# A change to a kernel

A Trainium2 kernel in raw Bass. Each change is traced through the code before it is run; then its result is given, and at the end why.

## The inputs

From the reference program:

~~~python
D_MODEL = 2048
BATCH = 1
SEQ = 256
DEPTH = 1
MIX_WIDTH = D_MODEL
RWKV_WIDTH = MIX_WIDTH // 2
RWKV_HEAD = 64
RWKV_HEADS = RWKV_WIDTH // RWKV_HEAD
DECAY_LORA = 64
AAA_LORA = 64
GATE_LORA = 160
RWKV_LN_EPS = 64e-5
ATT_WIDTH = MIX_WIDTH - RWKV_WIDTH
ATT_HEAD = 128
ATT_HEADS = ATT_WIDTH // ATT_HEAD
ATT_KV_HEADS = 2
IDX_HEADS = 16
IDX_HEAD = 64
TOPK_MAX = 256
Q_BLOCK = 128
ROPE_THETA = 500000.0
N_MEM = 256
CROSS_HEADS = 4
CROSS_HEAD = 128
D_FF = 4 * D_MODEL
NORM_EPS = 1e-5
RWKV_SPLITS = (RWKV_WIDTH, RWKV_WIDTH, RWKV_WIDTH, DECAY_LORA, AAA_LORA, GATE_LORA)
ATT_SPLITS = (ATT_WIDTH, ATT_KV_HEADS * ATT_HEAD, ATT_KV_HEADS * ATT_HEAD,
              IDX_HEADS * IDX_HEAD, IDX_HEAD, IDX_HEADS)
RWKV_COLS = sum(RWKV_SPLITS)
ATT_COLS = sum(ATT_SPLITS)
IN_COLS = RWKV_COLS + ATT_COLS
GRID_W = 64
CTX_LEN = 256
N_MIXERS = 3
N_MOD = 6
EPS = 1e-6
NEG_INF = -1e30
D_FF_2 = 5632
FFN_CONV = 3
CHUNK = 128
A_WIDTH = 2 * D_MODEL
A_GROUPS = 16
NA_HEADS = 16
def setup_inputs(seed=0):
    out = dict(first_inputs(seed))
    for name, value in second_inputs(seed + 1).items():
        if name != "x":
            out[name + "_2"] = value
    return out
def setup_inputs(seed=0):
    import zlib
    import numpy as np
    out = dict(_drawn_inputs(seed))
    spreads = {}
    factors = {'a0': 3.11,
     'k_k': 3.615,
     'lnx_w': 5.928,
     'lnx_b': 6.297,
     'norm_cross': 8.0,
     'norm_mem': 8.0,
     'norm_mlp': 7.546,
     'ffn_conv_b_2': 5.219}
    for name, (base, spread) in spreads.items():
        noise = np.random.default_rng([zlib.crc32(name.encode()), seed]).standard_normal(out[name].shape)
        drawn = base * np.exp(spread * noise) if base else spread * noise
        out[name] = jnp.asarray(drawn.astype(out[name].dtype))
    for name, factor in factors.items():
        out[name] = (out[name] * factor).astype(out[name].dtype)
    return out
~~~

## The kernel

This version passes the check below. Parts that the changes do not touch are left out, as marked.

~~~python
from contextlib import ExitStack
import numpy as np
import concourse.bass as bass
from concourse import mybir
F32 = mybir.dt.float32
F32R = mybir.dt.float32r
I32 = mybir.dt.int32
U8 = mybir.dt.uint8
ALU = mybir.AluOpType
ACT = mybir.ActivationFunctionType
AX_X = mybir.AxisListType.X
P = 128
T = 256
D = 2048
DC = D // P
RW = 1024
RWT = RW // P
# ... lines 18 to 21 left out
RING = 4
SLOT = 1024
# ... lines 24 to 29 left out
ADA_MLP = 128
ADA_UO = 64
ADA_V = 32
# ... lines 33 to 41 left out
NPAR = _n
# ... lines 43 to 49 left out
class Steps:
    def __init__(self, sems, names):
        self.sems, self.names, self.next = sems, names.split(), [0] * len(sems)
    def wait(self, eng, g, i, name):
        eng.wait_ge(self.sems[g], len(self.names) * i + self.names.index(name) + 1)
    def done(self, ins, g, name):
        assert self.names[self.next[g]] == name, (self.names[self.next[g]], name)
        self.next[g] = (self.next[g] + 1) % len(self.names)
        ins.then_inc(self.sems[g], 1)
def make_mixers(nc, at, sem, A, K, e):
    proj, par, col, one, ps, ident, act_in = (e[x] for x in "proj par col one ps ident act_in".split())
    apart, preload = e["apart"], e["preload"]
# ... lines 62 to 78 left out
    W = 9 * K
    OP = OR + 36 * K
# ... lines 81 to 86 left out
    sg = temps("sg", [P, T], OT0 + 4 * K, 6 * K, OP + 4 * K, W)
# ... lines 88 to 142 left out
    SWAPPED = {}
# ... lines 144 to 165 left out
    def sync(sp):
        for g in lanes:
            sp.wait_ge(YD.sems[g], RWKV_ALL)
    def loads(act):
        act.dma_start(blk[:, :, :], A["const"][:, C_BLK1:C_BLK1 + 2, :]).then_inc(mk_in, 16)
        act.dma_start(mk[:, :, :], A["masks"]).then_inc(mk_in, 16)
    def late_loads(act):
        act.dma_start(lwa0[:, :, :, :], A["lora"][0:2].rearrange("n p b c -> p n b c")).then_inc(lw_in, 16)
# ... lines 174 to 182 left out
    def gpsimd(pool):
# ... lines 184 to 195 left out
        pool.dma_start(posi[:, :], A["pos"].to_broadcast([P, T])).then_inc(pos_in, 16)
# ... lines 197 to 201 left out
        evacuated = lambda n: pool.wait_ge(e["evac_done"], 8 + 4 * n)
        def swap_halves(name, tile, last=None):
            if last:
                ID.wait(pool, 0, 0, last)
            g, half, starts = SWAPPED[name][0], 8 if name[0] == "r" else 16, (0, CH) if name[0] == "r" else (0,)
            for a in starts:
                for to, fr in ((a, a + half), (a + half, a)):
                    pool.dma_start(rt[g][to:to + half, :, :], proj[fr:fr + half, tile:tile + 2, 1:TW]).then_inc(swapped[g], 16)
# ... lines 210 to 305 left out
    def scalar(act):
        act.wait_ge(pre_d, 2)
        act.dma_start(lwa1[:, :, :, :], A["lora"][2:8].rearrange("n p b c -> p n b c")).then_inc(lw_in, 16)
# ... lines 309 to 386 left out
        for g in lanes:
            act.wait_ge(YD.sems[g], RWKV_ALL)
        act.dma_start(e["memx"][:, :, :], A["memT"]).then_inc(e["mem_in"], 16)
# ... lines 390 to 441 left out
    def index_vector(dve, n):
        def d(name, ins, chain=False):
# ... lines 444 to 497 left out
        if n == 72:
            dve.wait_ge(mk_in, 32)
            dve.tensor_scalar(omka, col("k_a", 0, RWT), -1.0, 1.0, ALU.mult, ALU.add).then_inc(pre_d, 1)
# ... lines 501 to 520 left out
        def jd(name, ins, chain=False):
# ... lines 522 to 539 left out
    def index_tensor(pe, g, s):
# ... lines 541 to 548 left out
        evacuated = lambda n: pe.wait_ge(e["evac_done"], 8 + 4 * n)
# ... lines 550 to 616 left out
    def pd(dve, i, g, name, ins, chain=False):
# ... lines 618 to 637 left out
    def decay_sum_d(dve, i):
        for g in lanes:
            PA.wait(dve, g, i, "sg")
# ... lines 641 to 652 left out
    def decayed_d(dve, i, which=lanes):
# ... lines 654 to 661 left out
    def grown_d(dve, i, which=lanes):
# ... lines 663 to 675 left out
        def cd(i, g, name, ins, chain=False):
# ... lines 677 to 723 left out
        def yd_(i, g, name, ins, chain=False):
# ... lines 725 to 757 left out
        def hd_(name, ins, chain=False):
# ... lines 759 to 826 left out
    rows = lambda c: slice(CH * c, CH * c + CH)
# ... lines 828 to 871 left out
    def turn_t(pe, i, which=lanes):
# ... lines 873 to 887 left out
    def tensor(pe):
# ... lines 889 to 891 left out
        def chunk_products(i):
            for g in lanes:
# ... lines 894 to 897 left out
                if i == 0 and g:
                    pe.wait_ge(e["evac_done"], e["p_done"])
# ... lines 900 to 1104 left out
            o = ps[:, 4 * (k % 2), :]
            pe.matmul(o[:, 0:P], v(0), pt[k % 2][:, 0, :], start=True, stop=True)
            pe.matmul(o[:, P:T], v(0), pt[k % 2][:, 1, :], start=True, stop=False)
            HT.done(pe.matmul(o[:, P:T], v(1), pt[k % 2][:, 2, :], start=False, stop=True), 0, f"o{k}")
# ... lines 1109 to 1115 stand in the diff
        end += ln
        for t in range(4):
            due.setdefault(max(R, end + 1 + (t * ln) // 8), []).append((g, t))
    assert max(due) < S + R
    for p in range(primed, R):
        split(0, p)
    def body(i, last):
        for p in range(R, S + R):
            if p < S:
                if not (isinstance(i, int) and i == 0 and p < primed):
                    split(i, p)
            elif not last:
# ... lines 1128 to 1133 stand in the diff
                aside(i, p)
        if last and ahead and tail_first:
            for p in range(RING):
                ahead(0, p)
    loop(iters, body)
def looped(eng):
    def loop(iters, body):
        body(0, iters == 1)
        if iters > 2:
            with eng.Fori(1, iters - 1) as i:
                body(i, False)
        if iters > 1:
            body(iters - 1, True)
    return loop
def unrolled(iters, body):
# ... lines 1149 to 1152 left out
def staged(t, *stages):
    for s, f in enumerate(stages):
        if t >= s and f:
            f(t - s)
    if t == 3:
        for q in range(1, len(stages)):
            for s in range(q, len(stages)):
                if stages[s]:
                    stages[s](3 - (s - q))
class Lin:
    def __init__(self, n0, g0, lens, iters):
        self.n0, self.g0, self.lens, self.iters, self.S = n0, g0, lens, iters, sum(lens)
# ... lines 1165 to 1174 left out
def build(nc, A, out):
# ... lines 1176 to 1178 left out
    def sems(names):
        return [sem(x) for x in names.split()]
# ... lines 1181 to 1183 left out
    K = 1024
    def at(name, shape, off, dt=F32, end=None):
        size = 4
        for d in shape[1:]:
            size *= d
        assert off + size <= (room if end is None else end), (name, off, size)
        return nc.alloc_sbuf_tensor_at(name, shape, dt, offset=base + off)
    O_RAW, O_HI, O_LO, O_XN, O_ACT, O_P = 16 * K, 32 * K, 48 * K, 64 * K, 96 * K, 128 * K
    O_KV = O_P + (NT * TW * 4 + 31) // 32 * 32
    O_ADA = O_KV + 8 * K
    O_PAR = O_ADA + 8 * K
    O_TMP = O_PAR + (NPAR * 4 + 31) // 32 * 32
    h = at("h", [P, DC, T], 0)
    raw = at("raw", [P, RING, SLOT], O_RAW)
    whi = at("whi", [P, RING, SLOT], O_HI, F32R)
    wlo = at("wlo", [P, RING, SLOT], O_LO, F32R)
    xn = at("xn", [P, DC, 2 * T], O_XN, F32R)
    act_in = at("act_in", [P, DC, 2 * T], O_ACT, F32R)
    proj = at("proj", [P, NT, TW], O_P)
    kv = at("kv", [P, 8, T], O_KV)
    adaw = at("adaw", [P, 2, SLOT], O_ADA)
    par = at("par", [P, NPAR], O_PAR)
    hl = at("hl", [P, 4, T], O_TMP)
    tt = at("tt", [P, 4, T], O_TMP + 4 * K)
    ss = at("ss", [P, T], O_TMP + 8 * K)
    rstd = at("rstd", [P, T], O_TMP + 9 * K)
# ... lines 1210 to 1219 stand in the diff
    nx = at("nx", [P, 2, T], O_P + 5 * K)
    qx = at("qx", [P, 4, T], O_P + 32 * K)
    vx = at("vx", [P, 4, 2, P], O_P + 36 * K)
# ... lines 1223 to 1232 stand in the diff
    wst = at("wst", [P, 16, P], O_ACT + 24 * K)
    wsr = [at("wsr0", [P, 16, P], O_KV), at("wsr1", [P, 16, P], O_ADA)]
    bsb = at("bsb", [P, 16, P], O_P + 40 * K, end=O_KV)
    ssq = at("ssq", [P, 2, 8], O_TMP + 11 * K + 736)
    scr = at("scr", [P, 16], O_TMP + 11 * K + 800)
    nfg = at("nfg", [P, DC], O_TMP + 11 * K + 928)
    nt = at("nt", [P, 8, 2], O_TMP + 11 * K + 864)
    avs = at("avs", [P, 8, 2], O_PAR + 4 * (COL["spare"]))
    zc = at("zc", [P, 4, T + 2], O_P)
    yc = at("yc", [P, 4, T], O_P + 8 * K)
    fin = at("fin", [P, DC, T], O_P + 16 * K)
    ps = ctx.enter_context(nc.psum_tensor("ps", [P, 8, 512], F32))
    def col(name, j=0, n=1):
        c = COL[name] + j
        return par[:, bass.ds(c, n)] if not isinstance(c, int) else par[:, c:c + n]
    def one(x):
        return x.rearrange("p a c -> p (a c)")
    L, n, g = {}, 0, 0
    for name, it, lens in [("w_in", 6, [8, 8]), ("mix_out", 1, [8] * 4), ("kv", 1, [8, 8]), ("q", 1, [8]),
                           ("o", 1, [2] * 4), ("mlp", 4, [8] * 8), ("a_v", 4, [8, 8]), ("a_uo", 2, [8] * 8),
                           ("ffn", 2, [8] * 12), ("ffn_tail", 1, [8] * 6 + [6] * 4)]:
        L[name] = Lin(n, g, lens, it)
        n += it * sum(lens)
        g += it * len(lens)
    NSLOT = n
    MEM_AT, CROSS_AT = 14, 9
    AHEAD = {"mix_out": "kv", "kv": "q", "q": "o", "o": "mlp", "mlp": "a_v", "a_v": "a_uo", "a_uo": "ffn",
             "ffn": "ffn_tail"}
    FED = ("w_in", "mlp", "a_v", "ffn")
    primed = lambda nm: 2 * RING if nm in FED else RING if nm in AHEAD.values() else 0
    LATE = ("q", "o", "mlp", "a_uo")
    TAIL_FIRST = ("q", "o", "mlp", "a_uo")
    w_landed = [sem(f"w_landed{r}") for r in range(RING)]
    x_in = [sem(f"x_in{q}") for q in range(4)]
# ... lines 1267 to 1279 stand in the diff
    y_done, y_sum, s_done, pads = sems("y_done y_sum s_done pads")
    NORM = {nm: k for k, nm in enumerate(["mix", "mem", "cross", "mlp", "final", "g0", "g1", "out"])}
    SQ, k = {}, 0
    for nm, c in [("mix", 16), ("mem", 16), ("cross", 16), ("mlp", 16), ("final", 32), ("g1", 16),
# ... lines 1284 to 1286 left out
    XP = {nm: 16 * k for k, nm in enumerate(["mix", "mem", "cross", "mlp", "g0", "g1"])}
    HS = {"mix_out": (0, "cross"), "o": (16, "mlp"), "mlp": (32, "final"), "a_uo": (96, "g1"),
          "ffn": (128, "out"), "ffn_tail": (160, "out")}
    SQ_AT = {"mix_out": SQ["cross"][0], "o": SQ["mlp"][0], "mlp": SQ["final"][0], "a_uo": SQ["g1"][0],
             "ffn": SQ["out"][0], "ffn_tail": SQ["out"][0]}
    stat_bank = {nm: L[ph].bank(0, 0) for nm, ph in [("mix", "w_in"),
# ... lines 1293 to 1301 left out
    AI = {"mlp": 0, "a_uo": 64, "ffn": 96, "ffn_tail": 128}
    loaded = []
    def preload(act, func):
        k = len(loaded)
        loaded.append(func)
        act.activation(scr[:, k:k + 1], zero[:, :], func)
    def apart(eng):
        eng.nop(nofuse=True)
    mixer = make_mixers(nc, at, sem, A, K, dict(O_HI=O_HI, O_ACT=O_ACT, O_KV=O_KV, proj=proj, par=par,
                                                col=col, one=one, ps=ps, ident=ident, act_in=act_in,
                                                evac_done=evac_done, apart=apart, preload=preload, memx=memx, mem_in=mem_in, par_in=par_in,
                                                O_HL=O_TMP, O_RAW=O_RAW, O_ADA=O_ADA, xn_ready=xn_ready, sh_done=sh_done,
# ... lines 1314 to 1320 stand in the diff
        if t < 3:
            eng.wait_ge(tile_done, 3 * lin.group(i, g) + t + 1)
        else:
            eng.wait_ge(slot_used, lin.slot(i, lin.ends[g]) + RING)
    XT = Steps([x_t], "s0 s1 s2 s3 pt0 pt1 o0 pt2 o1 pt3 o2 o3")
# ... lines 1326 to 1328 left out
    def cross_scalar(act, split):
        split(0, 0)
        preload(act, ACT.Exp)
        for k in range(6):
# ... lines 1333 to 1337 left out
            if 1 <= k <= 4:
                q = k - 1
                XT.wait(act, 0, 0, f"pt{q}")
                if q >= 2:
                    XT.wait(act, 0, 0, f"o{q - 2}")
# ... lines 1343 to 1346 left out
            if k >= 2:
                q = k - 2
                XT.wait(act, 0, 0, f"o{q}")
# ... lines 1350 to 1352 left out
    def cross_vector(dve, split):
        split(0, 0)
        for k in range(7):
            if k < 4:
                XT.wait(dve, 0, 0, f"s{k}")
# ... lines 1358 to 1405 left out
    v_summed, v_root, v_scaled, w_scaled, mixed, shaped = sems("v_summed v_root v_scaled w_scaled mixed shaped")
# ... lines 1407 to 1410 left out
    def rstd_scalar(act):
        preload(act, ACT.Sqrt)
        act.wait_ge(v_summed, 2)
        act.activation(avs[:, 2, :], avs[:, 1, :], ACT.Sqrt, scale=-2.0).then_inc(v_root, 1)
        act.wait_ge(v_summed, 6)
        act.wait_ge(mix_in, 32)
        for k in range(4):
            w = slice(4 * k, 4 * k + 4)
            act.activation(wsr[0][:, w, :], wst[:, w, :], ACT.Copy, scale=avs[:, 3, 0:1]).then_inc(w_scaled, 1)
# ... lines 1420 to 1447 left out
    def mixing(pe, g, s):
# ... lines 1449 to 1455 left out
        pe.wait_ge(evac_done, 8 + 4 * (uo.g0 + g))
# ... lines 1457 to 1464 left out
    def _(sp):
        for q in range(4):
            sp.dma_start(h[:, 4 * q:4 * q + 4, :], A["xT"][:, 4 * q:4 * q + 4, :]).then_inc(x_in[q], 16)
        def load(n, r):
            sp.wait_ge(lo_done, n + 1)
# ... lines 1470 to 1476 stand in the diff
            with sp.Fori(0, (n1 - n0) // 4) as q:
                for r in range(4):
                    load(n0 + 4 * q + r, r)
        first = L["mix_out"].n0
        stream(0, first)
        mixer["sync"](sp)
        for r in range(RING):
            load(first + r, r)
        sp.wait_ge(mixer["lo"], mixer["lo_all"])
        def stream_with_ada(n0, m0, count):
            with sp.Fori(0, (count - 4) // 4) as q:
# ... lines 1488 to 1494 left out
        mlp, a_v, uo = L["mlp"], L["a_v"], L["a_uo"]
# ... lines 1496 to 1498 left out
        stream_with_ada(a_v.n0, ADA_MLP, ADA_V)
        stream(uo.n0, uo.n0 + 68)
        sp.wait_ge(mixed, 16)
        stream_with_ada(uo.n0 + 64, ADA_MLP + ADA_V, ADA_V)
        stream(L["ffn"].n0, NSLOT)
        for q in range(4):
            sp.wait_ge(fin_done, 4 * q + 4)
            sp.dma_start(out[:, 4 * q:4 * q + 4, :], fin[:, 4 * q:4 * q + 4, :]).then_inc(out_in, 16)
        sp.wait_ge(out_in, 64)
    @block.gpsimd
    def _(pool):
# ... lines 1510 to 1518 stand in the diff
                pool.wait_ge(stat_done, 1 if nm == "cross" else NORM[nm])
            if nm == "mem":
                pool.wait_ge(stat_done, 1)
                pool.sem_inc(ss_done, 1)
            for m in range(*SQ[nm]) if part is None else part:
                q, two = m - n0, nm == "final"
# ... lines 1525 to 1537 left out
        for nm in ("mlp", "final", "g1", "out"):
            sum_squares(nm)
    @block.scalar
    def _(act):
        act.dma_start(par[:, :], A["par"]).then_inc(par_in, 16)
        act.dma_start(ident[:, :], A["const"][:, C_ID, :]).then_inc(const_in, 16)
        mixer["loads"](act)
        loop = looped(act)
        def split(lin):
            def f(i, p):
                r = p % RING
                act.wait_ge(w_landed[r], 16 * (lin.n0 // 4 + i * (lin.S // 4) + p // 4 + 1))
                act.wait_ge(slot_used, lin.slot(i, p) + 1)
                act.activation(whi[:, r, :], raw[:, r, :], ACT.Copy).then_inc(hi_done, 1)
            return f
        def half(lin, i, g, t):
            tile_wait(act, lin, i, g, t)
            act.wait_ge(evac_done, lin.tile(i, g, t) + 5)
            act.activation(hl[:, t, :], ps[:, lin.bank(g, t), T:2 * T], ACT.Copy).then_inc(hl_done, 1)
        def squares(src, dst, n0, chunks=range(DC)):
            for j in chunks:
                if j >= 4:
                    act.wait_ge(ss_done, n0 + j - 3)
                act.activation(dst[:, j % 4, :], src[:, j, :], ACT.Square).then_inc(sq_done, 1)
        def norm(nm):
            y, x = (nx[:, 1, :], nx[:, 0, :]) if nm in ("mem", "cross") else (nt[:, 1, :], nt[:, 0, :])
            act.wait_ge(rt_done, NORM[nm] + 1)
            act.activation(y, x, ACT.Sqrt, scale=-2.0).then_inc(rs_done, 1)
        def prepare(nm, shift=None, chunks=range(DC), ahead=None):
            dst, x = act_in if nm == "cross" else xn, sqm if nm == "mem" else tt
            for j in chunks:
# ... lines 1569 to 1572 left out
                act.activation(dst[:, j, 0:T], x[:, j % 4, :], ACT.Identity, bias=b).then_inc(xh_done, 1)
        def residual(nm, i, down):
            def f(g):
                def q(t):
                    if not sums_h(nm, i):
                        return
                    j = 4 * (g - down) + t
                    act.wait_ge(h_sum, HS[nm][0] + 16 * i + j + 1)
                    act.activation(tt[:, t, :], h[:, j, :], ACT.Square).then_inc(sq_done, 1)
                    if nm == "mlp":
                        if j >= 4:
                            act.wait_ge(ss_done, SQ_AT[nm] + 2 * (j - 4) + 2)
                        act.activation(tg[:, t, :], h[:, j, :], ACT.Square, scale=col("norm_final", j)).then_inc(sq_done, 1)
                return q
            return f
# ... lines 1588 to 1597 stand in the diff
            act.wait_ge(x_in[q], 16)
            squares(h, tt, 0, range(4 * q, 4 * q + 4))
        split(L["w_in"])(0, 0)
        norm("mix")
# ... lines 1602 to 1608 stand in the diff
                if j in MIXED:
                    c = MIXED.index(j)
                    if c >= 4:
                        act.wait_ge(sh_done, c - 3)
                    act.wait_ge(evac_done, lin.tile(i, g, t) + 9)
                    act.activation(tt[:, c % 4, :], proj[:, j, 0:T], ACT.Identity, bias=zero[:, :], scale=col("mu", mu_of(j)))\
                       .then_inc(mb_done, 1)
            staged(t, lambda t: half(lin, i, g, t), before)
# ... lines 1617 to 1641 left out
        def values(lin, b):
# ... lines 1643 to 1647 left out
                act.wait_ge(slot_used, lin.slot(0, lin.ends[1]) + RING)
            act.activation(vx[:, :, b, :], ps[:, lin.bank(1, 2 * b), :].rearrange("p (a c) -> p a c", a=4), ACT.Copy)\
               .then_inc(evac_done, 2)
            act.sem_inc(hl_done, 2)
# ... lines 1652 to 1658 stand in the diff
        prepare("mlp", ahead=split(L["mlp"]))
        def mlp(lin, i, g, t):
            if g < 4:
                staged(t, lambda t: half(lin, i, g, t), lambda t: high("mlp", i, 4 * g + t))
# ... lines 1663 to 1675 stand in the diff
        act.dma_start(bsb[:, :, :], A["bsb"]).then_inc(mix_in, 16)
        prepare("g0", 0, ahead=split(L["a_v"]))
        def a_v(lin, i, g, b):
            if b > 1:
# ... lines 1680 to 1686 left out
            act.activation(v, ps[:, lin.bank(g, 2 * b), :].rearrange("p (a c) -> p a c", a=2), ACT.Gelu_apprx_tanh)\
               .then_inc(evac_done, 2)
            act.wait_ge(evac_done, lin.tile(i, g, 2 * b + 1) + 9)
            act.activation(tt[:, 2 * b:2 * b + 2, :], v, ACT.Square, accum_out=ssq[:, b, o:o + 1]).then_inc(v_done, 1)
        run("a_v", a_v)
        act.sem_inc(hl_done, 32)
        rstd_scalar(act)
        def a_uo(lin, i, g, t):
            def gelu(t):
                act.wait_ge(evac_done, lin.tile(i, g, t) + 9)
                act.activation(tt[:, t, :], tt[:, t, :], ACT.Gelu_apprx_tanh).then_inc(g_done, 1)
            if g < 4:
                staged(t, lambda t: half(lin, i, g, t), gelu, lambda t: high("a_uo", i, 4 * g + t))
            else:
                staged(t, lambda t: half(lin, i, g, t), residual("a_uo", i, 4)(g))
# ... lines 1702 to 1708 stand in the diff
            def f(lin, i, g, t):
                if g >= up:
                    return staged(t, lambda t: half(lin, i, g, t), residual(nm, i, up)(g))
                k4 = FT[nm] + 4 * (len(lin.lens) - 4) * i + 4 * g
                def middle(t):
                    act.wait_ge(evac_done, lin.tile(i, g, t) + 9)
# ... lines 1715 to 1717 left out
                    w = lambda q: par[:, c + q:c + q + 1] if isinstance(c, int) else par[:, bass.ds(c + q, 1)]
                    act.activation(yc[:, t, :], zc[:, t, 1:T + 1], ACT.Identity, bias=w(3), scale=w(1))\
                       .then_inc(y_done, 1)
                def gate(t):
                    if t < 2:
                        act.wait_ge(y_sum, 2 * (k4 + t) + 2)
                        act.activation(yc[:, t, :], yc[:, t, :], ACT.Silu).then_inc(s_done, 1)
# ... lines 1725 to 1727 left out
                staged(t, lambda t: half(lin, i, g, t), middle, gate, hi)
            return f
        run("ffn", ffn("ffn", 8))
        run("ffn_tail", ffn("ffn_tail", 6))
        norm("out")
    @block.vector
# ... lines 1734 to 1740 stand in the diff
            def f(i, p):
                r = p % RING
                n = lin.slot(i, p)
                dve.wait_ge(hi_done, n + 1)
# ... lines 1745 to 1767 stand in the diff
            dve.tensor_tensor(dst, ps[:, lin.bank(g, t), 0:T], hl[:, t, :], ALU.add).then_inc(evac_done, 1)
        def norm(nm, eps, width=D):
            dve.wait_ge(stat_done, NORM[nm] + (2 if nm == "final" else 1))
            b = stat_bank[nm]
            if nm in norm_after:
                dve.wait_ge(evac_done, 8 + 4 * norm_after[nm])
            wide = nm in ("mem", "cross")
            half_x, root, y, sq = ((nx[:, 0, :], nx[:, 1, :], rstd[:, :], nx[:, 1, :]) if wide else
                                   (nt[:, 0, :], nt[:, 1, :], nt[:, 4 if nm == "final" else 2, :], nt[:, 3, :]))
# ... lines 1777 to 1799 left out
        def prepare(nm, src, gain, shift=None, chunks=range(DC), ahead=None):
            dst, x = act_in if nm == "cross" else xn, sqm if nm == "mem" else tt
# ... lines 1802 to 1806 left out
            for j in chunks:
# ... lines 1808 to 1810 left out
                if nm == "g0" and j == 4:
                    dve.tensor_copy(rstd[:, :], ps[:, spread_bank[nm], T:2 * T]).then_inc(h_normed, 1)
                    dve.wait_ge(h_normed, 1)
# ... lines 1814 to 1823 left out
        def residual(nm, i, down, gate=None):
            def f(g):
                def q(t):
                    m = 4 * (g - down) + t
                    if not sums_h(nm, i):
                        dve.wait_ge(ss_done, SQ_AT[nm])
                    elif nm == "mlp":
                        dve.wait_ge(ss_done, SQ_AT[nm] + max(0, 2 * (m - 4) + 2))
                    else:
                        dve.wait_ge(ss_done, SQ_AT[nm] + max(0, m - 3))
                    add(L[nm], i, g, t, tt[:, t, :])
                    dve.wait_ge(evac_done, L[nm].tile(i, g, t) + 9)
                    if gate is None:
                        ins = dve.tensor_tensor(h[:, m, :], h[:, m, :], tt[:, t, :], ALU.add)
                    else:
                        ins = dve.scalar_tensor_tensor(h[:, m, :], tt[:, t, :], mod[:, gate + m:gate + m + 1],
                                                       h[:, m, :], ALU.mult, ALU.add)
                    ins.then_inc(h_sum, 1)
                return q
            return f
        def low(nm, i, m):
# ... lines 1845 to 1861 stand in the diff
        def w_in(lin, i, g, t):
            def mix(t):
                j = 8 * i + 4 * g + t
                if j in MIXED:
                    dve.wait_ge(mb_done, MIXED.index(j) + 1)
                    x = proj[:, j, 1:TW]
                    dve.scalar_tensor_tensor(x, x, col("omu", mu_of(j)), tt[:, MIXED.index(j) % 4, :], ALU.mult, ALU.add)\
                       .then_inc(sh_done, 1)
            staged(t, lambda t: add(lin, i, g, t, proj[:, 8 * i + 4 * g + t, 1:TW]), mix)
        run("w_in", w_in, lambda i, p: mixer["index_vector"](dve, 16 * i + p))
# ... lines 1872 to 1888 left out
        dve.wait_ge(evac_done, 8 + 4 * L["o"].g0)
# ... lines 1890 to 1892 left out
        split(L["mlp"])(0, 0)
        prepare("mlp", h, lambda j: col("norm_mlp", j), ahead=split(L["mlp"]))
        def mlp(lin, i, g, t):
            def up(t):
                m = 4 * g + t
                dve.wait_ge(ss_done, SQ_AT["mlp"])
                add(lin, i, g, t, tt[:, t, :])
                dve.wait_ge(evac_done, lin.tile(i, g, t) + 9)
                dve.scalar_tensor_tensor(tt[:, t, :], tt[:, t, :], 0.0, tt[:, t, :], ALU.max, ALU.mult)\
                   .then_inc(r_done, 1)
            if g < 4:
# ... lines 1904 to 1934 stand in the diff
        def a_uo(lin, i, g, t):
            def u(t):
                dve.wait_ge(ss_done, SQ_AT["a_uo"])
                add(lin, i, g, t, tt[:, t, :])
            def times_s(t):
# ... lines 1940 to 1942 left out
                v = vmix[:, 16 * i + m, :] if isinstance(i, int) else one(vmix[:, bass.ds(16 * i + m, 1), :])
                dve.tensor_tensor(tt[:, t, :], tt[:, t, :], v, ALU.mult).then_inc(r_done, 1)
            if g < 4:
                staged(t, u, times_s, lambda t: low("a_uo", i, 4 * g + t))
# ... lines 1947 to 1962 stand in the diff
        dve.wait_ge(pads, 2)
        def ffn(nm, up):
            def f(lin, i, g, t):
                if g >= up:
                    return residual(nm, i, up, 80)(g)(t)
                k4 = FT[nm] + 4 * (len(lin.lens) - 4) * i + 4 * g
# ... lines 1969 to 1980 left out
                def product(t):
                    if t >= 2:
                        m = 2 * g + t - 2
                        dve.wait_ge(ss_done, SQ_AT[nm])
                        dve.wait_ge(s_done, (2 * (len(lin.lens) - 4) * i + FT[nm] // 2) + 2 * g + t - 1)
# ... lines 1986 to 1995 left out
        for j in range(DC):
            if j == 0:
                dve.wait_ge(spread_done, SPREADS.index("out") + 1)
            dve.scalar_tensor_tensor(fin[:, j, :], h[:, j, :], col("final_g", j), scale_of("out"), ALU.mult, ALU.mult)\
               .then_inc(fin_done, 1)
    @block.tensor
    def _(pe):
        pe.sem_inc(slot_used, RING)
        def group(lin, i, g, x, ready, aside=None):
            p0 = lin.ends[g] - lin.lens[g]
            for s in range(lin.lens[g]):
# ... lines 2007 to 2011 left out
                for c in range(2):
# ... lines 2013 to 2016 left out
                    for t in range(4):
                        if first:
                            pe.wait_ge(evac_done, lin.tile(i, g, t) + 1)
# ... lines 2020 to 2036 left out
        def group_by_token(lin, i, g, ready):
            p0 = lin.ends[g] - lin.lens[g]
            for s in range(lin.lens[g]):
                r = (p0 + s) % RING
                pe.wait_ge(lo_done, lin.slot(i, p0 + s) + 1 + RING)
                for c in range(2):
# ... lines 2043 to 2047 left out
                    for b in range(2):
                        if first:
                            pe.wait_ge(evac_done, lin.tile(i, g, 2 * b + 1) + 1)
# ... lines 2051 to 2058 left out
        def run(nm, x, ready, aside=None):
            lin = L[nm]
            def body(i, _):
                for g in range(len(lin.lens)):
                    xx, rd = (x(g), ready(i, g)) if callable(x) else (x, ready)
                    group(lin, i, g, xx, rd, aside)
            for i in range(lin.iters):
                body(i, i == lin.iters - 1)
        def stat(nm, after=None):
            b = stat_bank[nm]
            pe.wait_ge(ss_done, SQ[nm][1])
            if after is not None:
                pe.wait_ge(evac_done, 4 * after + 1)
# ... lines 2072 to 2075 left out
            for k, x in enumerate((ss, sg) if nm == "final" else (ss,)):
# ... lines 2077 to 2079 left out
        def spread(nm):
            b = spread_bank[nm]
            pe.wait_ge(rstd_done, RS[nm])
            for k in (2, 4) if nm == "g0" else (2,):
                for c in range(2):
# ... lines 2085 to 2091 stand in the diff
            pe.wait_ge(sq_done, j + 1)
            for c in range(2):
                ins = pe.matmul(ps[:, stat_bank["mix"] + c, 0:1], tt[:, j % 4, c * P:(c + 1) * P], ones[:, 0:1],
                                start=j == 0, stop=j == DC - 1)
            ins.then_inc(stat_done if j == DC - 1 else ss_done, 1)
        pe.wait_ge(const_in, 16)
        spread("mix")
        lin = L["w_in"]
        for i in range(lin.iters):
# ... lines 2101 to 2105 left out
        def mem_norm(g, s):
            if (g, s) == (1, 2):
                pe.wait_ge(evac_done, 8 + 4 * L["mix_out"].group(0, 1))
# ... lines 2109 to 2118 left out
        run("q", act_in, (xn_ready, XP["cross"]))
        pe.wait_ge(evac_done, 8 + 4 * L["o"].g0)
        cross_tensor(pe)
        XD.wait(pe, 0, 0, "lo3")
        run("o", act_in, None)
        stat("mlp", L["mlp"].g0)
# ... lines 2125 to 2147 stand in the diff
            for g in range(2):
                group_by_token(lin, i, g, XP["g0"] if i + g == 0 else None)
        for i in range(uo.iters):
# ... lines 2151 to 2159 stand in the diff
        run("ffn_tail", lambda g: xn if g < 6 else act_in,
            lambda i, g: {6: (ai_ready, AI["ffn_tail"])}.get(g))
        stat("out", L["ffn_tail"].g0 + 10)
        spread("out")
    ctx.close()
def _chunks(v):
    return np.asarray(v, np.float32).reshape(-1, P).T
def _slots(w, groups):
    rows = w.shape[0]
# ... lines 2169 to 2175 left out
def _plain(w, c0=0, n=None, r0=0, r1=None):
    n = w.shape[1] if n is None else n
    return _slots(w[r0:r1], [[(c, c + 512)] for c in range(c0, c0 + n, 512)])
def _arrays(x):
    f = {k: np.asarray(v) for k, v in x.items()}
    w_in = f["w_in"][0]
# ... lines 2182 to 2193 left out
    for q in range(4):
        s += _plain(up, D * q, D)
        s += _plain(down, r0=D * q, r1=D * q + D)
    a_in, a_out = f["a_w_in_2"][0], f["a_w_out_2"][0]
    s += _plain(a_in, 4096, 4096)
    for q in range(2):
        s += _plain(a_in, D * q, D)
        s += _plain(a_out, r0=D * q, r1=D * q + D)
    fu, fd = f["ffn_w_up_2"][0], f["ffn_w_down_2"][0]
    for a, b in ((0, 2048), (2048, 4096), (4096, FF2)):
# ... lines 2204 to 2210 stand in the diff
    for name, key in [("norm_mix", "norm_mix"), ("norm_cross", "norm_cross"), ("norm_mem", "norm_mem"),
                      ("norm_mlp", "norm_mlp"), ("w0", "w_decay0"), ("a0", "a0"), ("k_k", "k_k"), ("k_a", "k_a"),
                      ("lnx_w", "lnx_w"), ("lnx_b", "lnx_b"), ("ada_b", "ada_b_2"), ("g_v", "a_g_v_2")]:
        put(name, _chunks(f[key][0]))
    put("r_k", _chunks(f["r_k"][0].reshape(-1)))
# ... lines 2216 to 2219 left out
    put("c", _chunks(f["c_2"][0]))
# ... lines 2221 to 2226 left out
    for q, (width, half) in enumerate(((128, 16), (64, 8))):
# ... lines 2228 to 2232 left out
    const = np.zeros((P, 8, P), np.float32)
# ... lines 2234 to 2246 left out
    masks = np.zeros((P, 9, P), np.float32)
    s_, t_ = i[:, None] % CH, np.arange(CH)[None, :]
    masks[:, 0, 0:CH], masks[:, 0, CH:P] = s_ < t_, s_ <= t_
    for lv in range(6):
        b = 2 ** lv
        same_2b = s_ // (2 * b) == t_ // (2 * b)
        masks[:, 1 + lv, 0:CH] = same_2b & (s_ // b % 2 == 1) & (t_ // b % 2 == 0)
        masks[:, 1 + lv, CH:P] = same_2b & (t_ // b % 2 == 1) & (s_ // b % 2 == 0)
    masks[:, 7:9] = (np.arange(T) % CH != 0).reshape(2, P)
    lora = np.zeros((RWT, P, 4, P), np.float32)
    tiles = lambda w: w.reshape(w.shape[0], RWT, P).transpose(1, 0, 2)
    lora[:, 0:64, 0] = tiles(f["w_decay_up"][0])
    lora[:, 64:128, 1] = tiles(f["a_up"][0])
    lora[:, :, 2] = tiles(f["g_up"][0][0:128])
    lora[:, 0:32, 3] = tiles(f["g_up"][0][128:160])
# ... lines 2262 to 2268 stand in the diff
def kernel(**inputs):
    import concourse.bacc as bacc
    from concourse.bass_utils import run_bass_kernel_spmd
    nc = bacc.Bacc("TRN2", target_bir_lowering=False, num_devices=1)
    arrays = _arrays(inputs)
    A = {k: nc.dram_tensor(f"in_{k}", v.shape, mybir.dt.from_np(v.dtype), kind="ExternalInput").ap()
         for k, v in arrays.items()}
    out = nc.dram_tensor("out", (P, DC, T), F32, kind="ExternalOutput").ap()
    build(nc, A, out)
# ... lines 2278 to 2280 left out
~~~

## The check

Each version is built for the chip and then run in the instruction-level simulator with its race detector on. The run must end, and the outputs must be finite and agree with the reference within bounds. A version can fail by a data race, a semaphore race, a deadlock, NaN or inf, wrong values, a read of memory that it has not written, or a refusal by the build. The simulator fills memory that was never written with NaN and refuses most reads of bytes that still belong to an earlier tile.

## Change 1, to the kernel above

~~~diff
--- before.py
+++ after.py
@@ -1109,7 +1109,7 @@
     return dict(sync=sync, gpsimd=gpsimd, scalar=scalar, vector=vector, tensor=tensor, loads=loads,
                 late_loads=late_loads, lora_act=lora_act, index_scalar=index_scalar,
                 index_vector=index_vector, index_tensor=index_tensor, lo=HD.sems[0], lo_all=len(HD.names))
-def schedule(loop, iters, lens, split, evac, primed=0, ahead=None, aside=None, tail_first=False):
+def schedule(loop, iters, lens, split, evac, primed=0, ahead=None, aside=None, tail_first=False, early=None):
     S, R = sum(lens), RING + 1
     due, end = {}, 0
     for g, ln in enumerate(lens):
@@ -1128,6 +1128,8 @@
                 split(i + 1, p - S)
             elif ahead and p - S < RING and not tail_first:
                 ahead(0, p - S)
+            if early:
+                early(i, p)
             for g, t in due.get(p, ()):
                 evac(i, g, t)
             if aside:
@@ -1210,10 +1212,7 @@
     ident = at("ident", [P, P], O_TMP + 10 * K)
     ones = at("ones", [P, P], O_TMP + 10 * K + 512)
     mod = at("mod", [P, 96 + 2 * DC], O_TMP + 11 * K)
-    silu_c = at("silu_c", [P, DC], O_TMP + 11 * K + 512)
     zero = at("zero", [P, 1], O_TMP + 11 * K + 576)
-    pick = at("pick", [P, 31], O_TMP + 11 * K + 608)
-    ada = at("ada", [P, 16, 512], O_P)
     memx = at("memx", [P, DC, T], O_KV)
     sqm = at("sqm", [P, 4, T], O_P)
     ssm = at("ssm", [P, T], O_P + 4 * K)
@@ -1223,10 +1222,10 @@
     sx = at("sx", [P, 4, 2, T], O_P + 8 * K)
     pxt = at("pxt", [P, 2, 4, P], O_P + 44 * K)
     stx = at("stx", [P, 4, 4], O_PAR + 4 * (COL["spare"]))
-    tg = at("tg", [P, 4, T], O_P + 32 * K)
-    sg = at("sg", [P, T], O_P + 36 * K)
+    tg = at("tg", [P, 4, T], O_P)
+    sg = at("sg", [P, T], O_P + 4 * K)
     adaq = at("adaq", [P, 2, SLOT], O_KV)
-    adb = at("adb", [P, 8, 512], O_P + 32 * K)
+    cbc = at("cbc", [P, 2, SLOT], O_P + 32 * K)
     ada_land = [adaw[:, 0, :], adaw[:, 1, :], adaq[:, 0, :], adaq[:, 1, :]]
     vtk = at("vtk", [P, AWC // 2, 2, T], O_P)
     vmix = at("vmix", [P, AWC, T], O_P)
@@ -1267,13 +1266,13 @@
     ada_landed = [sem(f"ada_landed{r}") for r in range(4)]
     hi_done, lo_done, slot_used, tile_done, hl_done, evac_done = sems(
         "hi_done lo_done slot_used tile_done hl_done evac_done")
-    ada_sum, ada_red, row_done, mod_done = sems("ada_sum ada_red row_done mod_done")
+    ada_sum, mod_done, c_in, c_done = sems("ada_sum mod_done c_in c_done")
     par_in, const_in, mem_in, mix_in, out_in = sems("par_in const_in mem_in mix_in out_in")
     sq_done, ss_done, stat_done, rt_done, rs_done, rstd_done = sems(
         "sq_done ss_done stat_done rt_done rs_done rstd_done")
     rs2_done, spread_done, xp_done, xh_done, xn_ready = sems("rs2_done spread_done xp_done xh_done xn_ready")
     h_sum, r_done, ah_done, ai_ready, g_done, v_done = sems("h_sum r_done ah_done ai_ready g_done v_done")
-    cols_zero, silu_done, h_normed, fin_done = sems("cols_zero silu_done h_normed fin_done")
+    cols_zero, h_normed, fin_done = sems("cols_zero h_normed fin_done")
     x_t, x_a, x_d = sems("x_t x_a x_d")
     mb_done, sh_done, omu_done = sems("mb_done sh_done omu_done")
     m_t, m_a, m_d = sems("m_t m_a m_d")
@@ -1314,7 +1313,6 @@
                                                 p_done=8 + 4 * 12))
     norm_after = {"mlp": L["mlp"].g0, "final": L["a_v"].g0,
                   "g0": L["a_v"].g0, "g1": L["ffn"].g0, "out": L["ffn_tail"].g0 + 10}
-    red_bank = {"g0": stat_bank["final"] + 1, "g1": stat_bank["g1"] + 1}
     FT = {"ffn": 0, "ffn_tail": 64}
     FC = {"ffn": 0, "ffn_tail": 32}
     def tile_wait(eng, lin, i, g, t):
@@ -1470,7 +1468,7 @@
             sp.dma_start(raw[:, r, :], A["stream"][bass.ds(n, 1), :, :].rearrange("a p c -> (a p) c"))\
               .then_inc(w_landed[r], 16)
         def load_ada(m, r):
-            sp.wait_ge(ada_sum, 2 * m + 1)
+            sp.wait_ge(ada_sum, m + 1)
             sp.dma_start(ada_land[r], A["ada"][bass.ds(m, 1), :, :].rearrange("a p c -> (a p) c"))\
               .then_inc(ada_landed[r], 16)
         def stream(n0, n1):
@@ -1510,9 +1508,6 @@
         pool.memset(proj[:, :, 0:1], 0.0).then_inc(cols_zero, 1)
         pool.memset(zero[:, :], 0.0).then_inc(cols_zero, 1)
         pool.memset(ones[:, :], 1.0).then_inc(cols_zero, 1)
-        pool.memset(pick[:, 0:15], 0.0).then_inc(cols_zero, 1)
-        pool.memset(pick[:, 15:16], 1.0).then_inc(cols_zero, 1)
-        pool.memset(pick[:, 16:31], 0.0).then_inc(cols_zero, 1)
         def sum_squares(nm, part=None):
             n0 = SQ[nm][0]
             if NORM[nm] > 0 and nm != "mem":
@@ -1588,10 +1583,10 @@
         def high(nm, i, m):
             act.wait_ge(r_done, AI[nm] + 16 * i + m + 1)
             act.activation(act_in[:, m, 0:T], tt[:, m % 4, :], ACT.Copy).then_inc(ah_done, 1)
-        def run(nm, evac, aside=None):
+        def run(nm, evac, aside=None, early=None):
             lin = L[nm]
             schedule(unrolled if nm in ("w_in", "a_v", "a_uo") else loop, lin.iters, lin.lens, split(lin), lambda i, g, t: evac(lin, i, g, t),
-                     primed(nm), split(L[AHEAD[nm]]) if nm in AHEAD and nm not in LATE else None, aside, nm in TAIL_FIRST)
+                     primed(nm), split(L[AHEAD[nm]]) if nm in AHEAD and nm not in LATE else None, aside, nm in TAIL_FIRST, early)
         act.wait_ge(cols_zero, 2)
         preload(act, ACT.Sqrt)
         for q in range(4):
@@ -1602,7 +1597,6 @@
         split(L["w_in"])(0, 1)
         prepare("mix", ahead=split(L["w_in"]))
         act.wait_ge(par_in, 16)
-        act.activation(silu_c[:, :], col("c", 0, DC), ACT.Silu).then_inc(silu_done, 1)
         def w_in(lin, i, g, t):
             def before(t):
                 j = 8 * i + 4 * g + t
@@ -1652,7 +1646,14 @@
         run("kv", lambda lin, i, g, t: half(lin, i, g, t) if g == 0 else values(lin, t), cross_norm)
         run("q", half)
         cross_scalar(act, split(L["o"]))
-        run("o", lambda lin, i, g, t: staged(t, lambda t: half(lin, i, g, t), residual("o", i, 0)(g)))
+        act.wait_ge(XT.sems[0], len(XT.names))
+        act.dma_start(one(cbc[:, :, :]), A["crow"].to_broadcast([P, D])).then_inc(c_in, 16)
+        def silu(i, p):
+            if p == 6:
+                act.wait_ge(c_in, 16)
+                act.activation(one(cbc[:, :, :]), one(cbc[:, :, :]), ACT.Silu).then_inc(c_done, 1)
+                preload(act, ACT.Sqrt)
+        run("o", lambda lin, i, g, t: staged(t, lambda t: half(lin, i, g, t), residual("o", i, 0)(g)), early=silu)
         split(L["mlp"])(0, 0)
         norm("mlp")
         split(L["mlp"])(0, 1)
@@ -1663,13 +1664,9 @@
             else:
                 staged(t, lambda t: half(lin, i, g, t), residual("mlp", i, 4)(g))
         run("mlp", mlp)
-        def rows(nm, sums, n):
-            act.wait_ge(ada_red, 1 if nm == "g0" else 3)
-            act.activation(sums[0:n, 0, :], ps[0:n, red_bank[nm], :], ACT.Copy).then_inc(row_done, 1)
         split(L["a_v"])(0, 0)
         norm("final")
         norm("g0")
-        rows("g0", ada, 16)
         split(L["a_v"])(0, 1)
         act.wait_ge(mod_done, 1)
         act.dma_start(wst[:, :, :], A["wsT"]).then_inc(mix_in, 16)
@@ -1702,7 +1699,6 @@
         run("a_uo", a_uo)
         split(L["ffn"])(0, 0)
         norm("g1")
-        rows("g1", adb, 8)
         split(L["ffn"])(0, 1)
         prepare("g1", 48, ahead=split(L["ffn"]))
         def ffn(nm, up):
@@ -1734,7 +1730,7 @@
     def _(dve):
         dve.sem_inc(lo_done, RING)
         dve.sem_inc(evac_done, 8)
-        dve.sem_inc(ada_sum, 7)
+        dve.sem_inc(ada_sum, 4)
         links = [0]
         loop = looped(dve)
         def split(lin):
@@ -1745,23 +1741,20 @@
                 dve.tensor_tensor(wlo[:, r, :], raw[:, r, :], whi[:, r, :].bitcast(F32), ALU.subtract)\
                    .then_inc(lo_done, 1)
             return f
-        def sum_ada(sums, n0, per=32):
+        def sum_ada(n):
+            q, half, r = n // 2, n % 2, n % 4
+            dve.wait_ge(ada_landed[r], 16 * (n // 4) + 16)
+            if half:
+                dve.wait_ge(ada_sum, n + 4)
+            dve.tensor_tensor_reduce(ada_land[r], ada_land[r], cbc[:, half, :], 1.0,
+                                     mod[:, q:q + 1] if half else col("ada_b", q), ALU.mult, ALU.add, mod[:, q:q + 1])\
+               .then_inc(ada_sum, 1)
+        def sum_two_slots_on(n0):
             def f(i, p):
-                if p % 2 == 0:
-                    return
-                m = (p - 5) // 2
-                n, a = n0 + per * i + m, per // 8 * i + m // 8
-                dve.wait_ge(ada_landed[m % 4], 4 * n0 + 4 * per * i + 16 * (m // 4) + 16)
-                for c in range(2):
-                    dst = sums[:, a, :] if isinstance(a, int) else one(sums[:, bass.ds(a, 1), :])
-                    w = ada_land[m % 4][:, c * 512:(c + 1) * 512]
-                    s = silu_c[:, 2 * (m % 8) + c:2 * (m % 8) + c + 1]
-                    if m % 8 == 0 and c == 0:
-                        ins = dve.tensor_scalar(dst, w, s, None, ALU.mult)
-                    else:
-                        dve.wait_ge(ada_sum, 2 * n + c + 7)
-                        ins = dve.scalar_tensor_tensor(dst, w, s, dst, ALU.mult, ALU.add)
-                    ins.then_inc(ada_sum, 1)
+                if p % 2:
+                    if p == 5:
+                        sum_ada(n0 + 32 * i)
+                    sum_ada(n0 + 32 * i + (p - 3) // 2)
             return f
         def add(lin, i, g, t, dst):
             dve.wait_ge(hl_done, lin.tile(i, g, t) + 1)
@@ -1845,17 +1838,16 @@
             dve.wait_ge(ah_done, AI[nm] + 16 * i + m + 1)
             dve.tensor_tensor(act_in[:, m, T:2 * T], tt[:, m % 4, :], act_in[:, m, 0:T].bitcast(F32), ALU.subtract)\
                .then_inc(ai_ready, 1)
-        def run(nm, evac, aside=None):
+        def run(nm, evac, aside=None, early=None):
             lin = L[nm]
-            schedule(unrolled if nm in ("w_in", "a_v", "a_uo") else loop, lin.iters, lin.lens, split(lin), lambda i, g, t: evac(lin, i, g, t),
-                     primed(nm), split(L[AHEAD[nm]]) if nm in AHEAD and nm not in LATE else None, aside, nm in TAIL_FIRST)
+            schedule(unrolled if nm in ("w_in", "mlp", "a_v", "a_uo") else loop, lin.iters, lin.lens, split(lin), lambda i, g, t: evac(lin, i, g, t),
+                     primed(nm), split(L[AHEAD[nm]]) if nm in AHEAD and nm not in LATE else None, aside, nm in TAIL_FIRST, early)
         for q in range(4):
             dve.wait_ge(x_in[q], 16)
         dve.wait_ge(par_in, 16)
         norm("mix", EPS_1)
         split(L["w_in"])(0, 0)
         prepare("mix", h, lambda j: col("norm_mix", j), ahead=split(L["w_in"]))
-        dve.wait_ge(silu_done, 1)
         dve.wait_ge(cols_zero, 2)
         dve.tensor_scalar(col("omu", 0, 27), col("mu", 0, 27), -1.0, 1.0, ALU.mult, ALU.add).then_inc(omu_done, 1)
         dve.wait_ge(omu_done, 1)
@@ -1904,31 +1896,29 @@
                 staged(t, up, lambda t: low("mlp", i, 4 * g + t))
             else:
                 residual("mlp", i, 4)(g)(t)
-        run("mlp", mlp, sum_ada(ada, 0))
+        dve.wait_ge(c_done, 1)
+        run("mlp", mlp, early=sum_two_slots_on(0))
         norm("final", EPS_1)
         norm("g0", EPS_2)
         split(L["a_v"])(0, 0)
-        def modulation(q0, n, gain, nm):
-            dve.tensor_tensor(mod[:, q0:q0 + n].rearrange("p (a t) -> p a t", t=4),
-                              ps[:, red_bank[nm], 0:n].rearrange("p (t a) -> p a t", t=4),
-                              col("ada_b", q0, n).rearrange("p (a t) -> p a t", t=4), ALU.add).then_inc(mod_done, 1)
-            k = 1 if nm == "g0" else 4
-            dve.wait_ge(mod_done, k)
+        def modulation(n, gain, nm):
+            dve.wait_ge(ada_sum, 4 + n)
             dst = 96 if nm == "g0" else 96 + DC
+            k = 1 if nm == "g0" else 3
             dve.scalar_tensor_tensor(mod[:, dst:dst + DC], mod[:, gain:gain + DC], 1.0, col("norm_" + nm, 0, DC),
                                      ALU.add, ALU.mult).then_inc(mod_done, 1)
-            dve.wait_ge(mod_done, k + 1)
-        dve.wait_ge(ada_red, 2)
-        modulation(0, 64, 16, "g0")
+            dve.wait_ge(mod_done, k)
+        modulation(ADA_MLP, 16, "g0")
         dve.tensor_tensor(nfg[:, :], mod[:, 96:96 + DC], col("norm_final", 0, DC), ALU.mult).then_inc(mod_done, 1)
-        dve.wait_ge(mod_done, 3)
+        dve.wait_ge(mod_done, 2)
         prepare("g0", h, lambda j: nfg[:, j:j + 1], 0, ahead=split(L["a_v"]))
         def final_norm(i, p):
-            if p % 2 == 0 and i < 2:
+            if p % 2:
+                sum_ada(ADA_MLP + 8 * i + (p - 5) // 2)
+            elif i < 2:
                 j = 8 * i + (p - 6) // 2
                 dve.scalar_tensor_tensor(h[:, j, :], h[:, j, :], col("norm_final", j), rstd[:, :], ALU.mult, ALU.mult)\
                    .then_inc(h_normed, 1)
-            sum_ada(adb, ADA_MLP, 8)(i, p)
         run("a_v", lambda lin, i, g, t: None, final_norm)
         dve.wait_ge(h_normed, 1 + DC)
         rstd_vector(dve)
@@ -1947,16 +1937,13 @@
             else:
                 residual("a_uo", i, 4, 32)(g)(t)
         def beside(i, p):
-            if i == 1:
-                sum_ada(adb, ADA_MLP)(i, p)
             for k, (g, s) in enumerate(MIX_AT):
                 if (i, p) == (0, 8 * g + s + 4):
                     shape(dve, k)
-        run("a_uo", a_uo, beside)
+        run("a_uo", a_uo, beside, lambda i, p: sum_two_slots_on(ADA_MLP)(i, p) if i == 1 else None)
         norm("g1", EPS_2)
         split(L["ffn"])(0, 0)
-        dve.wait_ge(ada_red, 4)
-        modulation(64, 32, 64, "g1")
+        modulation(ADA_MLP + 2 * ADA_V, 64, "g1")
         prepare("g1", h, lambda j: mod[:, 96 + DC + j:97 + DC + j], 48, ahead=split(L["ffn"]))
         dve.memset(zc[:, :, 0:1], 0.0).then_inc(pads, 1)
         dve.memset(zc[:, :, T + 1:T + 2], 0.0).then_inc(pads, 1)
@@ -2085,7 +2072,7 @@
                     o = T * (k == 4) + c * P
                     ins = pe.matmul(ps[:, b, o:o + P], nt[:, k, c:c + 1].to_broadcast([P, P]), ident[:, :], start=True, stop=True)
             ins.then_inc(spread_done, 1)
-        pe.wait_ge(cols_zero, 6)
+        pe.wait_ge(cols_zero, 3)
         for _ in range(20):
             pe.matmul(ps[:, stat_bank["mix"] + 2, 0:P], ones[:, :], ones[:, :], start=True, stop=True)
         for j in range(DC):
@@ -2125,23 +2112,7 @@
         spread("mlp")
         run("mlp", lambda g: xn if g < 4 else act_in,
             lambda i, g: {0: (xn_ready, XP["mlp"]), 4: (ai_ready, AI["mlp"] + 16 * i)}.get(g))
-        def reduce_modulation(nm, after, sums, n, part):
-            b = red_bank[nm]
-            pe.wait_ge(evac_done, 4 * after + 2)
-            for a in part:
-                pe.wait_ge(ada_sum, 7 + 2 * ((0 if nm == "g0" else ADA_MLP) + 8 * a + 8))
-                ins = pe.matmul(ps[0:n, b, :], pick[:, 15 - a:15 - a + n], sums[:, a, :], start=a == 0, stop=a == n - 1)
-            if n - 1 in part:
-                ins.then_inc(ada_red, 1)
-        def turn_modulation(nm, sums, n):
-            pe.wait_ge(row_done, 1 if nm == "g0" else 2)
-            for t in range(4):
-                ins = pe.transpose(ps[:, red_bank[nm], t * n:(t + 1) * n], sums[0:n, 0, t * P:(t + 1) * P], ident[0:n, 0:n])
-            ins.then_inc(ada_red, 1)
-        reduce_modulation("g0", L["a_v"].g0, ada, 16, range(10))
         stat("final", L["a_v"].g0)
-        reduce_modulation("g0", L["a_v"].g0, ada, 16, range(10, 16))
-        turn_modulation("g0", ada, 16)
         spread("g0")
         lin = L["a_v"]
         for i in range(lin.iters):
@@ -2151,9 +2122,7 @@
             for g in range(8):
                 group(uo, i, g, xn if g < 4 else act_in, (ai_ready, AI["a_uo"] + 16 * i) if g == 4 else None,
                       (lambda g, s: mixing(pe, g, s)) if i == 0 else None)
-        reduce_modulation("g1", L["ffn"].g0, adb, 8, range(8))
         stat("g1", L["ffn"].g0)
-        turn_modulation("g1", adb, 8)
         spread("g1")
         run("ffn", lambda g: xn if g < 8 else act_in,
             lambda i, g: {0: (xn_ready, XP["g1"]), 8: (ai_ready, AI["ffn"] + 16 * i)}.get(g))
@@ -2204,7 +2173,7 @@
         s += _slots(fu, [[(c, c + 256), (FF2 + c, FF2 + c + 256)] for c in range(a, b, 256)])
         s += _plain(fd, r0=a, r1=b)
     stream = np.concatenate(s, 0)
-    ada = np.concatenate(_plain(f["ada_w_2"][0]), 0)
+    ada = np.ascontiguousarray(f["ada_w_2"][0].reshape(2, SLOT, 96, P).transpose(2, 0, 3, 1)).reshape(192, P, SLOT)
     par = np.zeros((P, NPAR), np.float32)
     def put(name, v, j=0):
         par[:, COL[name] + j:COL[name] + j + v.shape[1]] = v
@@ -2262,7 +2231,7 @@
     feat = lambda v: np.ascontiguousarray(v.T.reshape(DC, P, T).transpose(1, 0, 2))
     return {
         "xT": feat(f["x"][0]), "memT": feat(f["mem"][0]), "pos": f["positions"].astype(np.int32), "stream": stream,
-        "ada": ada, "par": par, "const": const, "masks": masks, "lora": lora,
+        "ada": ada, "par": par, "crow": f["c_2"].reshape(1, D), "const": const, "masks": masks, "lora": lora,
         "wsT": np.ascontiguousarray(f["a_w_s_2"][0].transpose(2, 0, 1)),
         "bsb": np.ascontiguousarray(np.broadcast_to(f["a_b_s_2"][0][None], (P, 16, P))),
     }
~~~

### Trace

1. The hunks in order.
 - `schedule` gains `early`, called after the split and before the evacuations at each p.
 - `silu_c`, `pick`, `ada`, `adb` go. `tg`, `sg` move to O_P and O_P+4K. `cbc` [P,2,1024] sits at O_P+32K.
 - Semaphores `ada_red`, `row_done`, `silu_done` go; `c_in`, `c_done` come. `red_bank` goes.
 - `load_ada` waits `m + 1` instead of `2*m + 1`; vector seeds `ada_sum` with 4 instead of 7.
 - Pool drops three `pick` memsets; the PE wait on `cols_zero` falls from 6 to 3.
 - Scalar: Silu over `cbc` during "o"; both `rows` calls go.
 - Vector: `sum_ada` becomes one `tensor_tensor_reduce`; "mlp" is unrolled on the vector side; `modulation` waits `ada_sum`.
 - PE drops the reductions and transposes.
 - Host: `ada` is relaid as 192 slots of [P, 1024]; `crow` is added.

2. Host layout. `ada_w_2[0]` is (2048, 12288). Reshape (2,1024,96,128), transpose (2,0,3,1) gives (96, 2, 128, 1024), then (192,128,1024). Slot n = 2q + half holds, at partition p, column 128q + p and rows half*1024 onward. `cbc[:, half, :]` holds c rows of the same half on all partitions. The sum yields mod[p, q] = output 128q + p, which matches `_chunks(ada_b)`. Slots number 192 = 128 + 32 + 32, matching ADA_MLP = 128 and two times ADA_V.

3. Slot counts by vector. "mlp" lens [8]*8: S = 64, R = 5, p from 5 to 68. Odd p: 5, 7, ..., 67, which is 32 values. At p = 5, `sum_ada(n0+32i)` then `(5-3)//2 = 1`; p = 7 gives 2; p = 65 gives 31; p = 67 gives 32. So n runs 0..32 in iteration 0, and iteration 1 at p = 5 would do `sum_ada(32)` again.
 Does slot 32 get summed twice? It depends on whether p reaches 67. In `schedule` the body is `for p in range(R, S + R)`, with R = RING + 1 = 5 and S = 64, so p ranges 5..68 and 67 is included. Odd numbers from 5 to 67 number (67-5)/2+1 = 32; with the extra at p = 5 there are 33 calls per iteration.

4. Follow the duplicate. The `if p == 5` branch has no test on i. Unrolled iteration 0: n = 0,1 (p=5), 2 (p=7), ..., 32 (p=67). Iteration 1: p = 5 gives n = 32 and `32 + 1` = 33. So slot 32 is summed twice unless the name is read differently. Slot 32 is q = 16, half 0: its accumulator seed is `col("ada_b", 16)` and it writes mod[:, 16]. Repeating an even half rewrites the same reduction.
 But `tensor_tensor_reduce` also writes its product to `ada_land[r]` in place: the second pass would multiply w*c by c again. Also `ada_sum` would gain an extra increment per iteration.

5. Recount of increments. After iteration 0, 33 calls give ada_sum = 4 + 33. Through four iterations there are 132 calls, against 128 slots; the last call is n = 0 + 96 + 32 = 128. Slot 128 is the first a_v slot. `stream_with_ada(n0, m0, count)` has a loop over `(count - 4) // 4`, with its remaining lines left out, so when ada slot 128 is loaded is not fully visible. The mlp loads also lie in left-out lines 1496-1498.

6. First failing event for slot 32: r = 0, wait `16*(32//4)+16 = 144` on ada_landed[0], that is nine loads into r = 0 (m = 0,4,...,32). Load m = 32 waits `ada_sum >= 33`, which needs 29 calls: satisfied at n = 28 summed. So slot 32 can land during iteration 0 and the p = 67 call passes, provided sync issues m = 32 by then. The sync loop pairs ada loads with stream slots in left-out lines; for a load that comes after stream slots needing `lo_done`, the vector supplies splits ahead by p, so the wait need not close a cycle. Iteration 1's p = 5 call then reads `ada_land[0]` again with the same wait already met.

7. What the second call reads. `ada_land[0]` holds w*c after the in-place output. No wait precedes an even half, so the result is sum(w*c*c) + ada_b in mod[:, 16] instead of sum(w*c) + ada_b. Then n = 33 waits `ada_sum >= 37`. By then 34 even and odd calls are issued, 4 + 33 = 37 is met by the first pass, so it does not cover the repeat. The odd half reads mod[:, 16] while the repeat's write may be in flight. The Trainium skill's VectorE page says a same-engine read after write needs a semaphore, and its DRAIN does not make it safe. Also the repeat reads bytes the p = 67 call wrote, but the intervening evacuation waits order that pair.

8. Loader side. From 37 on, `ada_sum` runs one high per iteration. Load m waits `m + 1`, meant for calls through m - 4. With one spare increment, load m = 36 (r = 0) waits 37, met after 33 calls, which is slot 32's first pass. The repeat of slot 32 then reads and writes `ada_land[0]` at iteration 1, p = 5. `load_ada`'s own wait covers only the first pass; the order of the loads in the left-out sync lines decides the rest. An SBUF data race between a DMA and the vector engine would need the load of slot 36 not to be ordered after the repeat.

9. Is the duplicate confirmed by the second phase? `sum_two_slots_on(ADA_MLP)` in "a_uo" runs only for i = 1, also S = 64, giving n0 + 32 + 0..32 = 160..192. Slot 192 does not exist: `ada` has 192 slots, 0..191. n = 192 has q = 96, r = 0 and waits ada_landed[0] at 16*48+16 = 784, but only 48 loads into r = 0 exist, totalling 768.
 The old schedule had `p - 5)//2` with `aside`, 32 calls for p 5..67. The new one gives 33 unless `early` is skipped at p = 67. The printed call `if early: early(i, p)` has no such skip in the visible lines. The wait of 784 is unmeetable, so the vector would stop there: a deadlock.

10. Correction check on the formula, since two "slots" at p = 5 suggest a lead of one. `p % 2` true, p = 67: (67-3)//2 = 32. p = 65: 31. The last valid index is reached at p = 65, so the 67 call overshoots unless the range stops earlier. `for p in range(R, S + R)` with the assert `max(due) < S + R` needs due up to below 69. RING = 4 is printed, and R = RING + 1 is on a printed context line. 
 R = 5 and S = 64 hold, so p = 67 is visited and the overshoot stands: 33 calls per iteration where 32 slots belong.

11. The other places.
 - `tensor_tensor_reduce` has two SBUF tensor inputs starting at partition 0 and writes over its input at equal addresses, so neither quadrant nor overlap trouble arises.
 - `cbc` occupies O_P+32K to 40K. `qx` [P,4,256] covers O_P+32K to 36K and `vx` 36K to 44K. The DMA follows `act.wait_ge(XT.sems[0], len(XT.names))`, so PE has finished the cross products, through o3, and its reads of `vx` are over. `fin` (16K to 32K) ends below `cbc`.
 - `tg` and `sg` at O_P to 5K overlay `sqm` and `ssm`, whose memory-norm work lies before "mlp". They end at the start of `nx`.
 - `cols_zero`: three memsets remain and PE waits 3.
 - `c_done` covers the vector's first use of `cbc`, and `c_in` covers Silu's read.
 - `mod_done` runs 1, 2, 3 and the waits are 1, 2, 3.

12. Forecast. The earliest fault is the repeat of slot 32 at the start of the second mlp iteration. It touches `ada_land[0]` after its first pass has already met `load_ada`'s own wait for slot 36. The left-out sync lines could delay that load. If so, the squared factor in mod[:, 16] and finally the unmeetable wait for slot 192 remain. The race is met first.

Verdict before the run: it fails with a data race (chance of passing: 4 in 100).

### Result

The version failed with a data race.

~~~text
RaceCondition: Single-core race (core 0)
READ(mod_65) without proper synchronization with prior op WRITE(mod_65) which is DVE instruction #1181, but this READ is only synchronized with DVE instructions through #1178.
Prior Instruction I-9378 : DVE TENSOR_TENSOR_REDUCE wait:S[ada_landed0]>=144 out=[dt.float32@adaw_57_set:[[2048, 128], [1, 1024]], dt.float32@mod_65_set+16:[[128, 128], [1, 1]]] in=[dt.float32@adaw_57_set:[[2048, 128], [1, 1024]], dt.float32@cbc_79_set:[[2048, 128], [1, 1024]], dt.float32@par_58_set+184:[[824, 128], [1, 1]], 1] isa_opcode=174 verify=True op_name=TENSOR_TENSOR_REDUCE rd1_en=True subdim=0 shape=CustomDveShape.TTSS imm2=0.0 row=1 perf_max=0 stateful=False 
Current Instruction I-9381 : DVE TENSOR_TENSOR_REDUCE wait:S[ada_sum]>=37 out=[dt.float32@adaw_57_set+1024:[[2048, 128], [1, 1024]], dt.float32@mod_65_set+16:[[128, 128], [1, 1]]] in=[dt.float32@adaw_57_set+1024:[[2048, 128], [1, 1024]], dt.float32@cbc_79_set+1024:[[2048, 128], [1, 1024]], dt.float32@mod_65_set+16:[[128, 128], [1, 1]], 1] isa_opcode=174 verify=True op_name=TENSOR_TENSOR_REDUCE rd1_en=True subdim=0 shape=CustomDveShape.TTSS imm2=0.0 row=1 perf_max=0 stateful=False 
~~~

## Trying a fix

Steps 3 and 4 found it. The prior op, with `ada_landed0` >= 144 and output `mod` +16, is slot 32 repeated. The current op is slot 33, whose `ada_sum` >= 37 was already met by 4 + 33 increments. One call per odd p is needed.

~~~diff
--- before.py
+++ after.py
@@ -1753,7 +1753,5 @@
             def f(i, p):
                 if p % 2:
-                    if p == 5:
-                        sum_ada(n0 + 32 * i)
-                    sum_ada(n0 + 32 * i + (p - 3) // 2)
+                    sum_ada(n0 + 32 * i + (p - 5) // 2)
             return f
         def add(lin, i, g, t, dst):
~~~

Odd p from 5 to 67 now gives 0 to 31, so each slot is summed once: 128 in "mlp", 32 in "a_v", 32 in "a_uo". Slot 33 waits for 37, which now includes slot 32, and slot 192 is never asked for. The totals 132 and 196 match `modulation`. The remaining risk is the left-out loader order and a fault in the new `cbc`, `tg` or `sg` places that the race hid; the slot index at each p is that of the old code. Chance of passing: 77 in 100.

The patched version passed the check.

By the count over p each slot is summed once, and the pass shows that no second fault stopped the check; the patched version was not run on a chip. The patch cures the fault. It gives up the one-slot lead from p = 5; the `early` call stays. "One call per odd p is needed" is too strong: each slot must be summed once. The forecast named the left-out loader order as an open risk. No further printed place needs mending.

## Why change 1 failed

The deciding rule comes from the race message and the Trainium skill's VectorE page: queue order does not make a same-engine read after write safe. Before the change, each chained sum waited `ada_sum` at `2 * n + c + 7`, which counted the sum just before it, and each slot was summed once. A chip would be harmed apart from that race: the repeat multiplies already-multiplied data by c again (not run). The wait for slot 192 could not be met either.

The trace in hindsight. The forecast of a data race was right, but step 12 ranked another pair first; step 7 had reached the reported one. Step 12 is right to name the repeat of slot 32, but wrong to pair it with the load of slot 36 as the first race; the message names the repeat's write of mod[:, 16] against the read by slot 33. Three smaller points are false. Step 8, "With one spare increment": load 36 waits 37, which 33 ordinary calls meet; no spare is needed. Step 7, "No wait precedes an even half": `sum_ada` waits `ada_landed[r]` before every slot; an even half only lacks a wait on `ada_sum`. Step 11, "`vx` 36K to 44K": 4*2*128*4 bytes is 4 KiB, so it ends at 40K. Steps 5, 6 and 8 lean on left-out loader lines for the DMA race. The patched version also lacks slot 192's wait and the double product.

To carry over. When an accumulation is rescheduled, count the calls per iteration against the slots and follow the first and last slot across the boundary. Then recompute whether a counting wait still names the instruction whose result it guards.
